# A change to a kernel

A Trainium2 kernel in raw Bass. Each change is traced through the code before it is run; then its result is given, and at the end why.

## The inputs

From the reference program:

~~~python
D_MODEL = 1024
BATCH = 1
SEQ = 128
DEPTH = 2
DEC_BATCH = 1
DEC_SEQ = 256
PAST_LEN = 128
GRID_W = 64
N_MIXERS = 2
N_CONV_LAYERS = (DEPTH + 1) // 2
N_DN_LAYERS = DEPTH // 2
D_FF = 2816
CONV_WIDTH = 31
DN_HEADS = 8
DN_DK = 128
DN_DV = 128
DN_QK = DN_HEADS * DN_DK
DN_VD = DN_HEADS * DN_DV
DN_PROJ = 2 * DN_QK + 2 * DN_VD + 4 * DN_HEADS
DN_SHORT_CONV = 3
DN_CHUNK = 64
N_MOD = 9
DEEPNORM_ALPHA = (2.0 * DEPTH) ** 0.25
DEEPNORM_BETA = (8.0 * DEPTH) ** -0.25
LN_EPS = 1e-5
kernel_name = "hybrid_conv_deltanet_flow_step"
_drawn_inputs = setup_inputs
def setup_inputs(seed: int = 0) -> dict:
    key = jax.random.key(seed)
    ks = jax.random.split(key, 32)
    f32 = jnp.float32
    nrm = lambda i, shape, s: jax.random.normal(ks[i], shape, f32) * s
    d = D_MODEL
    dt = jnp.exp(jax.random.uniform(ks[24], (N_DN_LAYERS, 2, DN_HEADS), f32, np.log(1e-3), np.log(1e-1)))
    return {
        "x_prompt": nrm(0, (BATCH, SEQ, d), 1.0),
        "x_sample": nrm(1, (DEC_BATCH, DEC_SEQ, d), 1.0),
        "state_delta": nrm(2, (DEC_BATCH, N_DN_LAYERS, 2, DN_HEADS, DN_DK, DN_DV), 0.3),
        "c": nrm(3, (DEC_BATCH, d), 1.0),
        "c_ctx": nrm(4, (d,), 1.0),
        "w_mod": nrm(5, (DEPTH, d, N_MOD * d), 0.5 * d ** -0.5),
        "b_mod": nrm(6, (DEPTH, N_MOD * d), 0.02),
        "ln_g": 1.0 + nrm(7, (DEPTH, 3, d), 0.02),
        "ln_b": nrm(8, (DEPTH, 3, d), 0.02),
        "ffn_w_in": nrm(9, (DEPTH, 2, d, 2 * D_FF), d ** -0.5),
        "ffn_w_out": nrm(10, (DEPTH, 2, D_FF, d), DEEPNORM_BETA * D_FF ** -0.5),
        "cv_w1": nrm(11, (N_CONV_LAYERS, d, 2 * d), d ** -0.5),
        "cv_b1": nrm(12, (N_CONV_LAYERS, 2 * d), 0.02),
        "cv_dw": nrm(13, (N_CONV_LAYERS, CONV_WIDTH, d), CONV_WIDTH ** -0.5),
        "cv_dwb": nrm(14, (N_CONV_LAYERS, d), 0.02),
        "cv_ln_g": 1.0 + nrm(15, (N_CONV_LAYERS, d), 0.02),
        "cv_ln_b": nrm(16, (N_CONV_LAYERS, d), 0.02),
        "cv_w2": nrm(17, (N_CONV_LAYERS, d, d), DEEPNORM_BETA * d ** -0.5),
        "cv_b2": nrm(18, (N_CONV_LAYERS, d), 0.02),
        "dn_w_in": nrm(19, (N_DN_LAYERS, d, DN_PROJ), d ** -0.5),
        "dn_conv": nrm(20, (N_DN_LAYERS, DN_SHORT_CONV, 2 * DN_QK + DN_VD), DN_SHORT_CONV ** -0.5),
        "dn_a_log": jnp.log(jax.random.uniform(ks[21], (N_DN_LAYERS, 2, DN_HEADS), f32, 1.0, 16.0)),
        "dn_dt_bias": jnp.log(jnp.expm1(dt)),
        "dn_norm_g": 1.0 + nrm(22, (N_DN_LAYERS, DN_DV), 0.02),
        "dn_w_out": nrm(23, (N_DN_LAYERS, DN_VD, d), DEEPNORM_BETA * DN_VD ** -0.5),
    }
def setup_inputs(seed=0):
    import zlib
    import numpy as np
    out = dict(_drawn_inputs(seed))
    spreads = {}
    factors = {'cv_b1': 8.0,
     'cv_dwb': 8.0,
     'cv_ln_g': 31.196,
     'cv_ln_b': 30.938,
     'cv_b2': 8.0,
     'dn_norm_g': 58.929}
    for name, (base, spread) in spreads.items():
        noise = np.random.default_rng([zlib.crc32(name.encode()), seed]).standard_normal(out[name].shape)
        drawn = base * np.exp(spread * noise) if base else spread * noise
        out[name] = __import__('jax').numpy.asarray(drawn.astype(out[name].dtype))
    for name, factor in factors.items():
        out[name] = (out[name] * factor).astype(out[name].dtype)
    return out
~~~

## The kernel

This version passes the check below. Parts that the changes do not touch are left out, as marked.

~~~python
import numpy as np
import concourse.bass as bass
from concourse import mybir
F32 = mybir.dt.float32
F32R = mybir.dt.float32r
ACT = mybir.ActivationFunctionType
ALU = mybir.AluOpType
ds = bass.ds
P = 128
D = 1024
KC = D // P
DEPTH = 2
DFF = 2816
FC = DFF // P
TP, TS = 128, 256
T = TP + TS
NT = T // P
GW = 64
TAPS = 31
H = 8
# ... lines 21 to 23 left out
RING = 4
DN_BLOCKS = 32
UNITS = (2 * FC + 3 * KC, 2 * KC + KC, 2 * FC + 3 * KC, 2 * FC + 3 * KC, DN_BLOCKS + KC, 2 * FC + 3 * KC)
UNIT0 = tuple(sum(UNITS[:s]) for s in range(6))
# ... lines 28 to 30 left out
COL_DW = 2 * P
COL_C = 3 * P + 120
# ... lines 33 to 42 stand in the diff
BASE = 1 << BASE_LEVEL
SYSTEMS = 2 * NT * H
def program(nc, x_prompt, x_sample, state_delta, c, c_ctx, w_mod, b_mod, ln_g, ln_b, ffn_w_in, ffn_w_out,
            cv_w1, cv_b1, cv_dw, cv_dwb, cv_ln_g, cv_ln_b, cv_w2, cv_b2,
            dn_w_in, dn_conv, dn_a_log, dn_dt_bias, dn_norm_g, dn_w_out,
            y_prompt, y_sample, new_state, stages=6):
    from contextlib import ExitStack
    ctx = ExitStack()
    with ctx:
# ... lines 52 to 69 left out
        cond = sb("cond", [P, KC, MOD_COLS])
        ident = sb("ident", [P, P])
        mean_w = sb("mean_w", [P, P])
# ... lines 73 to 75 left out
        square = sb("square", [P, 4, T])
        k_head = sb("k_head", [P, T])
        rstd = sb("rstd", [P, T])
        with ExitStack() as region:
            mod_raw = sb("mod_raw", [P, 4, D], F32, region)
# ... lines 81 to 111 left out
        with ExitStack() as region:
# ... lines 113 to 140 left out
            exp_a, tot, g_col, end_decay, g_decay, tot_decay, minus_beta_g, pre, soft, pos, log_a, beta = (
                sb(n, [P, NT, 2 * H], F32, region) for n in small_names)
# ... lines 143 to 149 stand in the diff
        decay = square[:, 0:2, :].rearrange("p d (t c) -> p d t c", c=P)
        q_decay = square[:, 2:4, :]
# ... lines 152 to 168 left out
        flipped = [flat4(tile)[0:SYSTEMS, 0:P * BASE // 2].rearrange("m (i b c) -> m i b c", i=BASE // 2, c=BASE) for tile in (square, h_full)]
        flipped_rows = [flat4(tile)[0:SYSTEMS, 0:P * BASE // 2].rearrange("m (i p) -> m i p", p=P) for tile in (square, h_full)]
        update = o_all[0:SYSTEMS].rearrange("m a t -> m (a t)")[:, P * BASE:P * BASE + (P // BASE) * (BASE // 2) ** 2]
        def every_other(ap, n, side):
            if len(ap.shape) == 2:
                return ap.rearrange("p (a s c) -> p a s c", s=2, c=1 << n)[:, :, side]
# ... lines 175 to 182 stand in the diff
            return bank[2 + d] if k != 1 else bank[d]
        consts = sem("consts")
# ... lines 185 to 194 left out
        mod_used = sem("mod_used")
        mod_copied = sem("mod_copied")
        mod_turned = sem("mod_turned")
        mod_ready = sem("mod_ready")
# ... lines 199 to 219 left out
        h_lo_ready = sem("h_lo_ready")
# ... lines 221 to 223 left out
        state_out = sem("state_out")
# ... lines 225 to 237 left out
        head_done = sem("head_done")
# ... lines 239 to 305 left out
        conv_lo = sem("conv_lo")
# ... lines 307 to 312 left out
        def norm_of(s):
            return s + (s > 0)
# ... lines 315 to 328 left out
        LAST_UNIT = UNIT0[stages - 1] + UNITS[stages - 1]
        def mod_col(s):
            return 72 * (s // 3) + 24 * (s % 3)
        def ffn_of(s):
# ... lines 333 to 346 stand in the diff
                if not first:
                    sp.wait_ge(w_hi_ready, u - RING + 1)
                    sp.wait_ge(w_lo_ready, u - RING + 1)
                sp.dma_start(w_raw[:, slot, 0:chunks], src).then_inc(w_in[slot], 16)
            def load_mod(g0, i, k, first=False):
                if not first:
                    sp.wait_ge(mod_used, KC * i + (KC * g0 + k - 3))
                src = w_mod[g0 // 9, k * P:(k + 1) * P, ds(i * D + g0 % 9 * D, D)]
                sp.dma_start(mod_raw[:, k % 4], src).then_inc(mod_in[k % 4], 16)
            def ffn_in_units(s, pair, eighth=0, beside=None, first=False, which=range(4)):
                wv = ffn_of(s)[0].rearrange("(k p) m -> p k m", p=P)
                for j in range(4):
                    col = (j % 2) * DFF + (j // 2) * P
                    if j in which:
                        load_unit(UNIT0[s] + 4 * pair + j, j, wv[:, :, ds(pair * (2 * P) + col, P)], first=first)
# ... lines 362 to 367 stand in the diff
                else:
                    ffn_in_units(0, 0, first=True, which=range(t - NT, t - NT + 1))
                sp.wait_ge(consts, 6)
# ... lines 371 to 378 left out
                for src, a, b in rows:
                    sp.dma_start(table[a:b, t, :], src).then_inc(table_in[t], 16)
            for g in range(MOD_FIRST):
                for k in range(KC):
                    load_mod(g, 0, k, first=(g == 0 and k < 4))
            ffn_in_units(0, 0, first=True, which=range(2, 4))
# ... lines 385 to 435 stand in the diff
                    sp.dma_start(dt_a[:, 1, :], dn_a_log[0].rearrange("d h -> (d h)").partition_broadcast(P)).then_inc(dn_small_in, 16)
                    sp.dma_start(norm_g[:, :], dn_norm_g.rearrange("a p -> p a")).then_inc(dn_small_in, 16)
                    with sp.Fori(1, DN_BLOCKS // 4) as i:
                        for j in range(4):
                            load_unit(u0 + 4 * i + j, j, wv[:, :, ds(i * (4 * P) + j * P, P)])
                    wv = dn_w_out[0].rearrange("(k p) m -> p k m", p=P)
# ... lines 442 to 445 left out
                    for h in range(H):
                        if h:
                            sp.wait_ge(state_out, 16 * h)
                        sp.wait_ge(head_done, h + 1)
                        sp.dma_start(s_old[:, :, :], s_src[:, h]).then_inc(state_in, 16)
                        sp.wait_ge(s_stored, 2 * h + 2)
# ... lines 452 to 457 stand in the diff
                sp.dma_start(y_dst[t][:, 512 * half:512 * half + 512], x_rows[:, t, 512 * half:512 * half + 512]).then_inc(out_done, 16)
            sp.wait_ge(out_done, 2 * 16 * NT)
            if stages > 4:
                sp.wait_ge(state_out, 16 * H)
        @block.gpsimd
        def _(pool):
            pool.memset(ident[:, :], 0.0).then_inc(consts, 1)
            pool.wait_ge(consts, 1)
            pool.memset(mean_w[:, :], 1.0 / D).then_inc(consts, 1)
# ... lines 467 to 471 left out
            pool.memset(cond[:, :, :], 0.0).then_inc(consts, 1)
# ... lines 473 to 477 left out
            def lower_h(k):
                for o in range(KC):
                    pool.wait_ge(h_hi_ready, KC * k + o + 1)
                    pool.tensor_tensor(h_lo[:, o], h_full[:, o % 4], h_hi[:, o].bitcast(F32), ALU.subtract).then_inc(h_lo_ready, 1)
            def sum_squares(norm):
                for j, (a, b) in enumerate(ADDS):
                    if j < 2:
                        pool.wait_ge(squared, KC * norm + 2 * j + 2)
                    else:
                        pool.wait_ge(sum_g, 3 * norm + 2)
                    pool.tensor_tensor(squares_at[a], squares_at[a], squares_at[b], ALU.add).then_inc(sum_g, 1)
            def conv_on_pool():
# ... lines 490 to 498 left out
                for o in range(KC):
                    pool.wait_ge(conv_hi, o + 1)
                    pool.tensor_tensor(h_lo[:, o], conv_full[:, o % 4], h_hi[:, o].bitcast(F32), ALU.subtract).then_inc(conv_lo, 1)
            def delta_on_pool():
# ... lines 503 to 529 left out
                for n in range(BASE_LEVEL, LEVELS):
                    b = 1 << n
                    for up in range(2):
                        part = masks[:, 2 * (n - BASE_LEVEL) + up].rearrange("p (a c) -> p a c", c=2 * b)[:, :, up * b:(up + 1) * b]
# ... lines 534 to 589 left out
        def _(act):
# ... lines 591 to 598 left out
            def squares(norm, src):
                for o in range(KC):
                    act.wait_ge(centred, KC * norm + o + 1)
                    act.activation(squares_at[o], src[:, o], ACT.Square).then_inc(squared, 1)
                act.wait_ge(var_added, norm + 1)
                act.activation(rstd[:, :], var_ps[:, 0:T], ACT.Sqrt, bias=eps[:, :]).then_inc(dev_ready, 1)
            def delta_on_scalar(u0):
# ... lines 606 to 642 left out
                def store_solved(form, half):
                    ps = bank[4 + 2 * form + half][:, 0:T].rearrange("p (c d t h) -> p d t h c", d=2, t=NT, h=H)
                    for d in range(2):
                        act.activation(base_inv[:, (form + d) % 2, d, :, :, half * (BASE // 2):(half + 1) * (BASE // 2)], ps[:, d], ACT.Copy).then_inc(base_ready, 1)
# ... lines 647 to 675 left out
                act.activation(begun[:, 3:4], eps[:, :], ACT.Copy).then_inc(head_done, 1)
                with act.Fori(0, H) as h:
# ... lines 678 to 705 left out
                    act.activation(o_all[:, ds(h, 1)], bank[6][:, 0:T].unsqueeze(1), ACT.Copy).then_inc(head_done, 1)
                act.wait_ge(head_done, H + 1)
                for h in range(H):
                    if h >= 4:
                        act.wait_ge(o_summed, h - 3)
                    act.activation(square[:, h % 4], o_all[:, h], ACT.Square).then_inc(o_squared, 1)
# ... lines 712 to 721 left out
            act.activation(cond[:, :, 0], params[:, COL_CCTX:COL_CCTX + KC], ACT.Silu).then_inc(cond_ready, 1)
            act.activation(cond[:, :, 1], params[:, COL_C:COL_C + KC], ACT.Silu).then_inc(cond_ready, 1)
# ... lines 724 to 729 left out
            for s in range(stages):
# ... lines 731 to 749 left out
                elif s == 1:
                    def row_product(o, tap):
                        n = (TAPS - 1) * o + tap - 1
                        src = glu_row[:, o, :, tap:tap + GW]
# ... lines 754 to 758 left out
                        else:
                            if n > 3:
                                act.wait_ge(tap_g, n - 3)
                            act.activation(row_prod[:, n % 4], src, ACT.Copy, scale=w).then_inc(row_tap, 1)
# ... lines 763 to 772 left out
                    for tap in range(TAPS):
                        if tap >= 4:
                            act.wait_ge(diag_used, tap - 3)
                        act.activation(diag[:, tap % 4], ident[:, :], ACT.Copy,
                                       scale=params[:, COL_DW + tap * KC + PE_CHUNK:COL_DW + tap * KC + PE_CHUNK + 1]).then_inc(diag_ready, 1)
# ... lines 778 to 784 left out
                    for o in range(KC):
                        act.wait_ge(conv_normed, o + 1)
                        if o >= 4:
                            act.wait_ge(conv_lo, o - 3)
# ... lines 789 to 804 left out
                for o in range(KC):
# ... lines 806 to 809 left out
                    if s + 1 < stages:
                        upper_h(s + 1, o)
        @block.vector
        def _(dve):
# ... lines 814 to 828 stand in the diff
                                  ALU.add).then_inc(small, 1)
            def fold(s):
                scale_of(s + 1)
                dve.wait_ge(small, 2 * s + 3)
                of_norm = lambda col: params[:, col + s * KC:col + (s + 1) * KC].unsqueeze(2).to_broadcast([P, KC, 2])
# ... lines 834 to 837 left out
            def modulate(k, o, src, scale, shift):
                if KC * k + o >= 4:
                    dve.wait_ge(h_lo_ready, KC * k + o - 3)
# ... lines 841 to 844 left out
            def deviation(norm, src, mean_there, count, meanwhile=None):
                dve.wait_ge(mean_there, count)
                for o in range(KC):
                    dve.tensor_tensor(src[:, o], src[:, o], mean_ps[:, 0:T], ALU.subtract).then_inc(centred, 1)
                for j, (a, b) in enumerate(ADDS):
                    if j < 2:
                        dve.wait_ge(squared, KC * norm + 2 * j + 6)
                    else:
                        dve.wait_ge(sum_v, 3 * norm + 2)
                    dve.tensor_tensor(squares_at[4 + a], squares_at[4 + a], squares_at[4 + b], ALU.add).then_inc(sum_v, 1)
                if meanwhile is not None:
                    meanwhile()
                dve.wait_ge(dev_ready, norm + 1)
# ... lines 858 to 863 stand in the diff
                    dve.wait_ge(sigm_ready, o + 1)
                    bias = params[:, COL_B1 + o:COL_B1 + o + 1]
# ... lines 866 to 874 left out
                def add_tap(chain, o, out, src, tap):
# ... lines 876 to 878 left out
                    if (chain, o) not in last:
                        scalars = (w, None, ALU.mult) if chain == "odd" else (w, dwb, ALU.mult, ALU.add)
                        dve.tensor_scalar(out, src, *scalars).then_inc(tap_v, 1)
                    else:
                        dve.wait_ge(tap_v, last[chain, o])
                        dve.scalar_tensor_tensor(out, src, w, out, ALU.mult, ALU.add).then_inc(tap_v, 1)
                    taps += 1
                    last[chain, o] = taps
                def tap_step(o, tap):
# ... lines 888 to 897 left out
                    if tap == TAPS - 1:
# ... lines 899 to 901 left out
                        assert taps == v_taps_done(o)
# ... lines 903 to 927 stand in the diff
                    n = 5 * first + 5 * j
# ... lines 929 to 932 left out
                    for g, a, b in GROUPS:
# ... lines 934 to 945 stand in the diff
                    dve.tensor_copy(sel_qk[:, :, :], one(2 * H, 2))
# ... lines 947 to 960 left out
                for b in range(H):
# ... lines 962 to 966 left out
                    if b == 0:
# ... lines 968 to 971 left out
                        dve.tensor_reduce(fold_b[:, :], ident[:, :].rearrange("p (b c) -> p c b", c=BASE), mybir.AxisListType.X, ALU.add).then_inc(fold_step, 1)
# ... lines 973 to 1127 left out
                dve.wait_ge(head_done, H + 1)
# ... lines 1129 to 1157 left out
                lower_w(j, j)
            for s in range(stages):
# ... lines 1160 to 1169 stand in the diff
                            dve.tensor_tensor(act_lo[:, ds(2 * pair + q, 1)], act_full[:, ds(q, 1)],
# ... lines 1171 to 1185 stand in the diff
                elif s == 4:
                    delta_on_vector(u0)
                dve.wait_ge(mod_ready, 3 * s + 3)
# ... lines 1189 to 1192 left out
                def add_gated(done, count, o, ps):
                    dve.wait_ge(done, count)
# ... lines 1195 to 1198 left out
                if is_ffn[s]:
                    v0 = u0 + 2 * FC
                    def out_body(i, units):
                        for q in range(12):
                            if q % 3 == 2:
# ... lines 1204 to 1218 stand in the diff
                    for o in range(KC):
                        add_gated(unit_used, u0 + DN_BLOCKS + o + 1, o, bank[2 + o % 2])
                        if o < KC - 1 and u0 + DN_BLOCKS + o + RING < LAST_UNIT:
                            lower_w(u0 + DN_BLOCKS + o + RING, o % RING)
                more = s + 1 < stages
# ... lines 1224 to 1240 left out
            for n in range(2 * NT):
                half, t = n // NT, n % NT
                dve.wait_ge(turned, 5 + KC + n + 1)
                dve.tensor_copy(x_rows[:, t, 512 * half:512 * half + 512], bank[n % 4][:, :]).then_inc(rows_ready, 1)
        @block.tensor
        def _(pe):
# ... lines 1247 to 1250 left out
            def unit(u, slot, ps, hi, lo, chunks, first=True, last=True):
                pe.wait_ge(w_lo_ready, u + 1)
# ... lines 1253 to 1259 stand in the diff
                    for slot, ps in slots:
# ... lines 1261 to 1297 stand in the diff
                        if j == 0:
# ... lines 1299 to 1308 stand in the diff
                def sum_squares_of(m):
                    b = SUM_ORDER[m]
# ... lines 1311 to 1412 left out
                with pe.Fori(0, H) as h:
                    pe.wait_ge(qk_ready, 2 * h + 2)
                    pe.wait_ge(head_done, h + 1)
# ... lines 1416 to 1454 left out
                    def solve(k, ready, count):
                        for d in range(2):
                            pe.wait_ge(ready, count + d)
# ... lines 1458 to 1503 left out
            for t in range(5):
# ... lines 1505 to 1507 left out
                pe.transpose(bank[t % 4][:, 0:P], table[:, t, :], ident[:, :]).then_inc(turned, 1)
# ... lines 1509 to 1518 left out
            for g in range(MOD_FIRST):
                for k in range(KC):
                    mod_slice(g, 0, k)
                turn_mod(g, 0)
            for s in range(stages):
# ... lines 1524 to 1549 stand in the diff
                        for q in range(12):
                            a, b = FFN_THIRDS[q % 3]
                            pe.wait_ge(act_lo_ready, f0 + b)
                            unit(v0 + 12 * i + q, q % RING, bank[(q // 3) % 2][:, 0:T], act_hi, act_lo, range(a, b),
# ... lines 1554 to 1611 stand in the diff
                    delta_on_tensor(u0)
                pe.wait_ge(r_summed, KC * (s + 1))
# ... lines 1614 to 1620 stand in the diff
                if n >= 4:
                    pe.wait_ge(rows_ready, n - 3)
                for o in range(4):
                    mm = pe.transpose(bank[n % 4][:, o * P:(o + 1) * P], x[:, 4 * half + o, t * P:(t + 1) * P], ident[:, :])
                mm.then_inc(turned, 1)
_INS = ['x_prompt', 'x_sample', 'state_delta', 'c', 'c_ctx', 'w_mod', 'b_mod', 'ln_g', 'ln_b', 'ffn_w_in', 'ffn_w_out',
        'cv_w1', 'cv_b1', 'cv_dw', 'cv_dwb', 'cv_ln_g', 'cv_ln_b', 'cv_w2', 'cv_b2',
# ... lines 1628 to 1643 left out
~~~

## The check

Each version is built for the chip and then run in the instruction-level simulator with its race detector on. The run must end, and the outputs must be finite and agree with the reference within bounds. A version can fail by a data race, a semaphore race, a deadlock, NaN or inf, wrong values, a read of memory that it has not written, or a refusal by the build. The simulator fills memory that was never written with NaN and refuses most reads of bytes that still belong to an earlier tile. The race detector takes semaphore waits and drains, with what follows from them, as order. Queue order serves between TensorE's matmuls and transposes, except in the row-tile case below; on another engine it does not order a compute instruction's write after an earlier compute instruction's read, whatever the distance. It also counts as data races, when nothing orders them, two engines on one PSUM bank and 32-partition quadrant, reads included; two matmuls from different row tiles of one tiling mode into one bank and quadrant; and two Pool instructions in which different Q7 cores both read or both write the same 16 partitions, the cores being counted from each operand's start partition. A wait on an engine's compute instruction covers its earlier compute instructions. Most reads of SBUF or PSUM bytes last written under another tensor's name are refused, padding included.

## Change 1, to the kernel above

~~~diff
--- before.py
+++ after.py
@@ -33,10 +33,10 @@
 COL_DNCONV = 4 * P
 COL_B1, COL_DWB, COL_CLNG, COL_CLNB, COL_B2, COL_CCTX = (4 * P + n for n in (72, 88, 96, 104, 112, 120))
 MOD_FIRST = 2
-MOD_BESIDE_IN = {0: 3, 2: 4}
-MOD_BESIDE_OUT = {3: 2}
-MOD_BESIDE_GLU = 4
-MOD_BESIDE_TAPS = 3
+MOD_BESIDE_IN = {0: 3, 2: 1}
+MOD_IN_NORM = {0: 2, 1: 2, 2: 2, 3: 1, 4: 1}
+MOD_BESIDE_GLU = 2
+MOD_IN_CONV_NORM = 2
 MOD_COLS = 32
 MW = D // 4
 BASE_LEVEL = 4
@@ -143,7 +143,7 @@
             ab_rows = sb("ab_rows", [4 * H, T], F32, region)
             ab = sb("ab", [P, NT, 4 * H], F32, region)
             carrier = sb("carrier", [P, 14], F32, region)
-        mod_rows = square[:, 0, 0:MW]
+        mod_rows = [square[:, half, 0:MW] for half in range(2)]
         lin = step_p[:, :, :, :].rearrange("p d t c -> p d (t c)")
         v_silu = v_beta[:, :, :, :].rearrange("p d t c -> p d (t c)")
         z = r
@@ -175,8 +175,8 @@
             return ap.rearrange("p t (a s c) -> p t a s c", s=2, c=1 << n)[:, :, :, side]
         bank = [ctx.enter_context(nc.psum_tensor(f"bank{n}", [P, 512], F32)) for n in range(8)]
         mean_ps, var_ps = bank[4], bank[5]
-        mod_ps = bank[6][:, 0:MW]
-        mod_turned_ps = bank[7][:, 0:2 * P]
+        mod_ps = [bank[6][:, half * MW:(half + 1) * MW] for half in range(2)]
+        mod_turned_ps = [bank[7][:, half * 2 * P:(half + 1) * 2 * P] for half in range(2)]
         def systems_ps(ps):
             return ps[:, 0:T].rearrange("p (t h c) -> p t h c", t=NT, h=H)
         def u_bank(k, d):
@@ -333,14 +333,25 @@
             return ffn_w_in[s // 3, (s % 3) // 2], ffn_w_out[s // 3, (s % 3) // 2]
         is_ffn = [s % 3 != 1 for s in range(6)]
         ffns = [sum(is_ffn[:s]) for s in range(7)]
-        mod_in_chunk = [MOD_FIRST + sum(MOD_BESIDE_IN.get(k, 0) + MOD_BESIDE_OUT.get(k, 0) + (k == 1) * (MOD_BESIDE_GLU + MOD_BESIDE_TAPS)
-                                        for k in range(s)) for s in range(6)]
-        mod_taps_chunk = mod_in_chunk[1] + MOD_BESIDE_GLU
-        mod_out_chunk = [g + MOD_BESIDE_IN.get(s, 0) for s, g in enumerate(mod_in_chunk)]
+        mod_in_chunk, mod_norm_chunk = {}, {}
+        chunk, half_of = MOD_FIRST, [0] * (9 * DEPTH)
+        for k in range(stages):
+            mod_in_chunk[k] = chunk
+            chunk += MOD_BESIDE_IN.get(k, 0)
+            if k == 1:
+                mod_conv_chunk = chunk + MOD_BESIDE_GLU
+                half_of[chunk + 1] = half_of[mod_conv_chunk + 1] = 1
+                chunk = mod_conv_chunk + MOD_IN_CONV_NORM
+            mod_norm_chunk[k] = range(chunk, chunk + MOD_IN_NORM.get(k, 0))
+            if MOD_IN_NORM.get(k, 0) == 2:
+                half_of[chunk + 1] = 1
+            chunk += MOD_IN_NORM.get(k, 0)
+        assert chunk == 9 * DEPTH
+        mod_glu = range(mod_in_chunk[1], mod_conv_chunk)
+        mod_conv = range(mod_conv_chunk, mod_conv_chunk + MOD_IN_CONV_NORM)
+        BEFORE_NORM = 4
         def in_slices(q):
             return (range(0, 2), *(range(n, n + 1) for n in range(2, KC)), range(0))[q]
-        def out_slices(s, q):
-            return range(q, q + 1) if s in MOD_BESIDE_OUT and q < KC else range(0)
         @block.sync
         def _(sp):
             def load_unit(u, slot, src, chunks=8, first=False):
@@ -362,6 +373,16 @@
                     if beside is not None:
                         for k in {3: (0, 1), 4: (2,), 5: (3,), 6: (4,), 7: (5, 6, 7)}.get(eighth + j, ()):
                             load_mod(mod_in_chunk[s], beside, k)
+            def load_norm_slices(groups, part):
+                if part == 0:
+                    for g in groups[:1]:
+                        for k in range(BEFORE_NORM, KC):
+                            load_mod(g, 0, k)
+                for g in groups[1:]:
+                    for k in range(4 * part, 4 * part + 4):
+                        load_mod(g, 0, k)
+            def load_glu_slice(m):
+                load_mod(mod_glu[0], m // KC, m % KC)
             for t in range(5):
                 if t < NT:
                     sp.dma_start(x_rows[:, t, :], x_src[t]).then_inc(x_in[t], 16)
@@ -385,51 +406,63 @@
             for s in range(stages):
                 u0 = UNIT0[s]
                 if is_ffn[s]:
-                    if s in MOD_BESIDE_IN:
-                        n = 0
-                        if s == 0:
-                            for half in range(2):
-                                ffn_in_units(s, half, 4 * half, 0, which=range(4 * half))
-                            n = 1
-                        with sp.Fori(n, MOD_BESIDE_IN[s]) as i:
+                    if s == 0:
+                        for half in range(2):
+                            ffn_in_units(s, half, 4 * half, 0, which=range(4 * half))
+                        with sp.Fori(1, MOD_BESIDE_IN[s]) as i:
                             for half in range(2):
                                 ffn_in_units(s, 2 * i + half, 4 * half, i)
-                        for pair in range(2 * MOD_BESIDE_IN[s], FC // 2):
-                            ffn_in_units(s, pair)
+                        with sp.Fori(2 * MOD_BESIDE_IN[s], FC // 2) as i:
+                            ffn_in_units(s, i)
                     else:
-                        with sp.Fori(0, FC // 2) as i:
+                        ffn_in_units(s, 0)
+                        load_norm_slices(mod_norm_chunk[s - 1], 0)
+                        ffn_in_units(s, 1, which=range(0, 2))
+                        load_norm_slices(mod_norm_chunk[s - 1], 1)
+                        ffn_in_units(s, 1, 0, 0 if s in MOD_BESIDE_IN else None, which=range(2, 4))
+                        if s in MOD_BESIDE_IN:
+                            ffn_in_units(s, 2, 4, 0)
+                        with sp.Fori(2 + (s in MOD_BESIDE_IN), FC // 2) as i:
                             ffn_in_units(s, i)
                     wv = ffn_of(s)[1].rearrange("(k p) m -> p k m", p=P)
                     with sp.Fori(0, 2) as i:
                         for q in range(12):
                             a, b = FFN_THIRDS[q % 3]
                             load_unit(u0 + 2 * FC + 12 * i + q, q % RING, wv[:, a:b, ds(i * (4 * P) + (q // 3) * P, P)], b - a)
-                            for k in out_slices(s, q):
-                                load_mod(mod_out_chunk[s], i, k)
                 elif s == 1:
                     wv = cv_w1[0].rearrange("(k p) m -> p k m", p=P)
-                    for n in range(2 * KC + 2):
-                        i, j = n // 4, n % 4
+                    def load_first(n):
+                        col = n // 4 * (2 * P) + (n % 2) * D + (n % 4 // 2) * P
+                        load_unit(u0 + n, n % RING, wv[:, :, col:col + P])
+                    def load_second(n):
+                        load_unit(u0 + 2 * KC + n, n % RING, wv2[:, :, n * P:(n + 1) * P])
+                    wv2 = cv_w2[0].rearrange("(k p) m -> p k m", p=P)
+                    for n in range(RING):
+                        load_first(n)
+                    load_norm_slices(mod_norm_chunk[0], 0)
+                    for n in (4, 5):
+                        load_first(n)
+                    load_norm_slices(mod_norm_chunk[0], 1)
+                    for n in range(6, 2 * KC + 4):
                         if n < 2 * KC:
-                            col = i * (2 * P) + (j % 2) * D + (j // 2) * P
-                            load_unit(u0 + n, j, wv[:, :, col:col + P])
-                        if n >= 2:
-                            for k in (2 * (n - 2), 2 * (n - 2) + 1):
-                                load_mod(mod_in_chunk[1], k // KC, k % KC)
-                    wv = cv_w2[0].rearrange("(k p) m -> p k m", p=P)
-                    for i in range(KC // 4):
-                        for k in range(4):
-                            load_mod(mod_taps_chunk, i, k)
-                        for j in range(4):
-                            load_unit(u0 + 2 * KC + 4 * i + j, j, wv[:, :, (4 * i + j) * P:(4 * i + j + 1) * P])
-                        for k in range(4, KC):
-                            load_mod(mod_taps_chunk, i, k)
-                    for k in range(KC):
-                        load_mod(mod_taps_chunk, MOD_BESIDE_TAPS - 1, k)
+                            load_first(n)
+                        else:
+                            load_second(n - 2 * KC)
+                        if n >= 7:
+                            load_glu_slice(n - 7)
+                    for m in range(13, KC * MOD_BESIDE_GLU):
+                        load_glu_slice(m)
+                    for k in range(BEFORE_NORM):
+                        load_mod(mod_conv[0], 0, k)
+                    for n in range(4, KC):
+                        load_second(n)
+                    load_norm_slices(mod_conv, 0)
+                    load_norm_slices(mod_conv, 1)
                 elif s == 4:
                     wv = dn_w_in[0].rearrange("(k p) m -> p k m", p=P)
                     for j in range(RING):
                         load_unit(u0 + j, j, wv[:, :, j * P:(j + 1) * P])
+                    load_norm_slices(mod_norm_chunk[3], 0)
                     sp.wait_ge(mean_ready, s)
                     sp.dma_start(w_ab[:, :, :], dn_w_in[0, :, DN_BLOCKS * P:].rearrange("(k p) m -> p k m", p=P)).then_inc(dn_small_in, 16)
                     sp.dma_start(dt_a[:, 0, :], dn_dt_bias[0].rearrange("d h -> (d h)").partition_broadcast(P)).then_inc(dn_small_in, 16)
@@ -452,6 +485,11 @@
                         sp.dma_start(s_dst[:, h], s_out[:, :, :]).then_inc(state_out, 16)
                     for o in range(RING, KC):
                         load_unit(u0 + DN_BLOCKS + o, o % RING, wv[:, :, o * P:(o + 1) * P])
+                    sp.wait_ge(state_out, 16 * H)
+                    sp.wait_ge(head_done, H + 1)
+                for g in mod_norm_chunk[s][:1]:
+                    for k in range(BEFORE_NORM):
+                        load_mod(g, 0, k)
             for n in range(2 * NT):
                 half, t = n // NT, n % NT
                 sp.wait_ge(rows_ready, n + 1)
@@ -814,15 +852,24 @@
             def lower_w(u, slot):
                 dve.wait_ge(w_hi_ready, u + 1)
                 dve.tensor_tensor(w_lo[:, slot], w_raw[:, slot], w_hi[:, slot].bitcast(F32), ALU.subtract).then_inc(w_lo_ready, 1)
-            def copy_mod(g0, i):
+            def copy_mod(g0, i, half=0):
                 dve.wait_ge(mod_used, KC * i + KC * (g0 + 1))
-                dve.tensor_copy(mod_rows, mod_ps).then_inc(mod_copied, 1)
-            def store_mod(g0, i):
+                dve.tensor_copy(mod_rows[half], mod_ps[half]).then_inc(mod_copied, 1)
+            def store_mod(g0, i, half=0):
                 dve.wait_ge(mod_turned, i + g0 + 1)
                 pairs = lambda ap: ap.rearrange("p (j e) c -> p j e c", e=2)
-                src = mod_turned_ps.rearrange("p (e j c) -> p j e c", e=2, j=4)[:, :, :, 0:2]
+                src = mod_turned_ps[half].rearrange("p (e j c) -> p j e c", e=2, j=4)[:, :, :, 0:2]
                 bias = params[:, ds(KC * i + (COL_BMOD[g0 // 9] + g0 % 9 * KC), KC)].unsqueeze(2).to_broadcast([P, KC, 2])
                 dve.tensor_tensor(pairs(mod[:, ds(KC * i + KC * g0, KC), :]), src, pairs(bias), ALU.add).then_inc(mod_ready, 1)
+            def copy_groups(groups):
+                dve.wait_ge(mod_used, KC * (groups[-1] + 1))
+                for g in groups:
+                    copy_mod(g, 0, half_of[g])
+            def store_groups(groups):
+                if groups:
+                    dve.wait_ge(mod_turned, groups[-1] + 1)
+                for g in groups:
+                    store_mod(g, 0, half_of[g])
             def scale_of(k):
                 dve.wait_ge(mod_ready, 3 * k + 2)
                 dve.tensor_scalar(scale1[:, :, :], mod[:, mod_col(k) + KC:mod_col(k) + 2 * KC, :], 1.0, None,
@@ -858,6 +905,7 @@
                 dve.reciprocal(rstd[:, :], rstd[:, :]).then_inc(rstd_ready, 1)
                 dve.wait_ge(rstd_ready, norm + 1)
             def conv_on_vector(u0):
+                copy_groups(mod_norm_chunk[0])
                 dve.wait_ge(pads_ready, 2)
                 taps, last = 0, {}
                 def glu(o):
@@ -903,25 +951,22 @@
                 for o in range(KC):
                     glu(o)
                     for j in range(V_BESIDE_GLU):
-                        if o % 2 and j == 3:
-                            copy_mod(mod_in_chunk[1], o // 2)
-                        if o % 2 == 0 and o and j == 12:
-                            store_mod(mod_in_chunk[1], o // 2 - 1)
+                        if o == 0 and j == 10:
+                            store_groups(mod_norm_chunk[0])
                         tap_step(*V_TAPS[V_BESIDE_GLU * o + j])
                         if j in (4, 9):
                             u = u0 + 2 * o + (j == 9) + RING
                             lower_w(u, u % RING)
-                beside_taps = {0: (store_mod, mod_in_chunk[1], MOD_BESIDE_GLU - 1), 20: (copy_mod, mod_taps_chunk, 0), 26: (store_mod, mod_taps_chunk, 0),
-                               38: (copy_mod, mod_taps_chunk, 1), 42: (store_mod, mod_taps_chunk, 1),
-                               56: (copy_mod, mod_taps_chunk, 2), 60: (store_mod, mod_taps_chunk, 2)}
                 for n, (o, tap) in enumerate(V_TAPS[V_BESIDE_GLU * KC:]):
-                    if n in beside_taps:
-                        take, g0, i = beside_taps[n]
-                        take(g0, i)
+                    if n == 4:
+                        copy_groups(mod_glu)
+                    if n == 12:
+                        store_groups(mod_glu)
                     tap_step(o, tap)
                 deviation(1, conv, conv_mean, 1)
                 for o in range(KC):
                     dve.tensor_tensor(conv[:, o], conv[:, o], rstd[:, :], ALU.mult).then_inc(conv_normed, 1)
+                copy_groups(mod_conv)
             def delta_on_vector(u0):
                 def short_conv(first, j, out, ps):
                     w = [params[:, ds(first + (COL_DNCONV + tap * 3 * H + j), 1)] for tap in range(3)]
@@ -934,12 +979,14 @@
                         dve.wait_ge(lin_step, n + 2 + g)
                         dve.scalar_tensor_tensor(out[:, a:b - 1], ps[:, a + 1:b], w[2], out[:, a:b - 1], ALU.mult, ALU.add).then_inc(lin_step, 1)
                     dve.wait_ge(lin_step, n + 5)
+                copy_groups(mod_norm_chunk[3])
                 with dve.Fori(0, 2 * H // 4) as i:
                     for j in range(4):
                         dve.wait_ge(unit_used, u0 + 4 * i + j + 1)
                         short_conv(4 * i, j, lin[:, j % 2], bank[j])
                         lower_w(u0 + 4 * i + j + RING, j)
                         dve.wait_ge(silu_done, 4 * i + j + 1)
+                store_groups(mod_norm_chunk[3])
                 def select(h, ahead):
                     one = lambda rows, n: (ident[0:rows, ahead:ahead + n * H].rearrange("p (n c) -> p n c", c=H)[:, :, ds(h, 1)]
                                            .to_broadcast([rows, n, P]))
@@ -1160,10 +1207,12 @@
                 u0 = UNIT0[s]
                 if is_ffn[s]:
                     f0 = FC * ffns[s]
-                    def in_pair(pair, beside=None):
+                    def in_pair(pair, beside=None, taken=()):
                         for q in range(2):
                             if q and beside is not None:
                                 copy_mod(mod_in_chunk[s], beside)
+                            if q:
+                                store_groups(taken)
                             dve.wait_ge(silu_ready, f0 + 2 * pair + q + 1)
                             dve.tensor_tensor(act_full[:, q], silu_g[:, q], bank[q][:, 0:T], ALU.mult).then_inc(act_ready, 1)
                             dve.wait_ge(act_hi_ready, f0 + 2 * pair + q + 1)
@@ -1171,15 +1220,21 @@
                                               act_hi[:, ds(2 * pair + q, 1)].bitcast(F32), ALU.subtract).then_inc(act_lo_ready, 1)
                             for j in range(2):
                                 lower_w(u0 + 4 * pair + 2 * q + j + RING, 2 * q + j)
-                    if s in MOD_BESIDE_IN:
+                    if s == 0:
                         with dve.Fori(0, MOD_BESIDE_IN[s]) as i:
                             in_pair(2 * i)
                             in_pair(2 * i + 1, i)
                             store_mod(mod_in_chunk[s], i)
-                        for pair in range(2 * MOD_BESIDE_IN[s], FC // 2):
-                            in_pair(pair)
+                        with dve.Fori(2 * MOD_BESIDE_IN[s], FC // 2) as i:
+                            in_pair(i)
                     else:
-                        with dve.Fori(0, FC // 2) as i:
+                        copy_groups(mod_norm_chunk[s - 1])
+                        in_pair(0, taken=mod_norm_chunk[s - 1])
+                        if s in MOD_BESIDE_IN:
+                            in_pair(1)
+                            in_pair(2, 0)
+                            store_mod(mod_in_chunk[s], 0)
+                        with dve.Fori(1 + 2 * MOD_BESIDE_IN.get(s, 0), FC // 2) as i:
                             in_pair(i)
                 elif s == 1:
                     conv_on_vector(u0)
@@ -1204,15 +1259,13 @@
                                 add_gated(unit_used, v0 + 12 * i + q + 1, 4 * i + q // 3, bank[(q // 3) % 2])
                             if q < units:
                                 lower_w(v0 + 12 * i + q + RING, q % RING)
-                            if s in MOD_BESIDE_OUT and q == KC:
-                                copy_mod(mod_out_chunk[s], i)
-                            if s in MOD_BESIDE_OUT and q == KC + 2:
-                                store_mod(mod_out_chunk[s], i)
                     out_body(0, 12)
                     out_body(1, 12 - RING if s == stages - 1 else 11)
                 elif s == 1:
                     for o in range(KC):
                         add_gated(y_ready, o + 1, o, y_biased[:, o % 2])
+                        if o == 3:
+                            store_groups(mod_conv)
                         if o < KC - 1 and u0 + 2 * KC + o + RING < LAST_UNIT:
                             lower_w(u0 + 2 * KC + o + RING, o % RING)
                 elif s == 4:
@@ -1253,7 +1306,7 @@
                 for n, k in enumerate(chunks):
                     mm = split_product(ps, slot, n, hi[:, k], lo[:, k], first and n == 0, last and n == len(chunks) - 1)
                 mm.then_inc(unit_used, 1)
-            def units_of_input(u, slots, ready, count):
+            def units_of_input(u, slots, ready, count, beside=()):
                 pe.wait_ge(w_lo_ready, u + 2)
                 for k in range(KC):
                     pe.wait_ge(ready, count + k + 1)
@@ -1261,37 +1314,56 @@
                         mm = split_product(ps[:, 0:T], slot, k, h_hi[:, k], h_lo[:, k], k == 0, k == KC - 1)
                         if k == KC - 1:
                             mm.then_inc(unit_used, 1)
+                    for g in beside:
+                        mod_slice(g, 0, k)
             def keep_warm(n):
                 for _ in range(n):
                     pe.matmul(bank[7][:, 0:P], mean_w[:, :], ident[:, :], start=True, stop=True)
-            def variance(norm):
+            def variance(norm, beside=()):
                 for o in range(KC):
                     pe.wait_ge(squared, KC * norm + o + 1)
-                    keep_warm(1)
+                    if o < BEFORE_NORM and beside:
+                        mod_slice(beside[0], 0, o)
+                    else:
+                        keep_warm(1)
                 for j, done in enumerate((sum_g, sum_v)):
                     pe.wait_ge(done, 3 * norm + 3)
                     mm = pe.matmul(var_ps[:, 0:T], mean_w[:, :], squares_at[4 * j], start=(j == 0), stop=(j == 1))
                 mm.then_inc(var_added, 1)
-                keep_warm(2)
+                for g in beside[:1]:
+                    for k in range(BEFORE_NORM, KC):
+                        mod_slice(g, 0, k)
+                if not beside:
+                    keep_warm(2)
                 pe.wait_ge(dev_ready, norm + 1)
-                keep_warm(10)
+                if not beside:
+                    keep_warm(10)
                 pe.wait_ge(rstd_ready, norm + 1)
                 keep_warm(10)
             def mod_slice(g0, i, k):
-                if k == 0 and not (isinstance(i, int) and g0 + i == 0):
+                half = half_of[g0 + i] if isinstance(i, int) else 0
+                if k == 0 and not isinstance(i, int):
                     pe.wait_ge(mod_copied, i + g0)
+                elif k == 0:
+                    same = [g for g in range(g0 + i) if half_of[g] == half]
+                    if same:
+                        pe.wait_ge(mod_copied, same[-1] + 1)
                 pe.wait_ge(mod_in[k % 4], i * 32 + (32 * g0 + 16 * (k // 4 + 1)))
                 for j in range(4):
-                    mm = pe.matmul(mod_ps[MOD_COLS * j:MOD_COLS * (j + 1), :], cond[:, k, :], mod_raw[:, k % 4, MW * j:MW * (j + 1)],
+                    mm = pe.matmul(mod_ps[half][MOD_COLS * j:MOD_COLS * (j + 1), :], cond[:, k, :], mod_raw[:, k % 4, MW * j:MW * (j + 1)],
                                    start=(k == 0), stop=(k == KC - 1))
                 mm.then_inc(mod_used, 1)
-            def turn_mod(g0, i):
+            def turn_mod(g0, i, stored=0):
                 if not (isinstance(i, int) and g0 + i == 0):
-                    pe.wait_ge(mod_ready, i + g0)
+                    pe.wait_ge(mod_ready, i + g0 - stored)
                 pe.wait_ge(mod_copied, i + g0 + 1)
+                half = half_of[g0 + i] if isinstance(i, int) else 0
                 for e in range(2):
-                    mm = pe.transpose(mod_turned_ps[:, e * P:(e + 1) * P], mod_rows[:, e * P:(e + 1) * P], ident[:, :])
+                    mm = pe.transpose(mod_turned_ps[half][:, e * P:(e + 1) * P], mod_rows[half][:, e * P:(e + 1) * P], ident[:, :])
                 mm.then_inc(mod_turned, 1)
+            def turn_groups(groups):
+                for n, g in enumerate(groups):
+                    turn_mod(g, 0, n)
             def delta_on_tensor(u0):
                 with pe.Fori(0, 2 * H // 4) as i:
                     for j in range(4):
@@ -1299,10 +1371,13 @@
                             units_of_input(u0 + 4 * i, ((0, bank[0]), (1, bank[1])), h_lo_ready, KC * 4)
                         elif j >= 2:
                             unit(u0 + 4 * i + j, j, bank[j][:, 0:T], h_hi, h_lo, range(KC))
+                turn_groups(mod_norm_chunk[3])
                 def turn_v(b):
                     pe.wait_ge(silu_done, 2 * H + b + 1)
                     if b >= 2:
                         pe.wait_ge(v_stored, b - 1)
+                    if b == 1:
+                        pe.wait_ge(mod_ready, mod_norm_chunk[3][-1] + 1)
                     for t in range(NT):
                         mm = pe.transpose(bank[6 + b % 2][:, t * P:(t + 1) * P], v_silu[:, b % 2, t * P:(t + 1) * P], ident[:, :])
                     mm.then_inc(v_turned, 1)
@@ -1524,26 +1599,33 @@
                 u0 = UNIT0[s]
                 if is_ffn[s]:
                     f0 = FC * ffns[s]
-                    def in_pair(pair, eighth=0, beside=None):
+                    def in_pair(pair, eighth=0, beside=None, taken=()):
                         for q in range(2):
                             for j, ps in ((2 * q, bank[q]), (2 * q + 1, bank[2 + q])):
                                 if j == 0:
-                                    units_of_input(u0 + 4 * pair, ((0, bank[0]), (1, bank[2])), h_lo_ready, KC * s)
+                                    units_of_input(u0 + 4 * pair, ((0, bank[0]), (1, bank[2])), h_lo_ready, KC * s, taken[1:])
                                 elif j >= 2:
                                     unit(u0 + 4 * pair + j, j, ps[:, 0:T], h_hi, h_lo, range(KC))
+                                if j == 2:
+                                    turn_groups(taken)
                                 if beside is not None:
                                     for k in in_slices(eighth + j):
                                         mod_slice(mod_in_chunk[s], beside, k)
                             pe.wait_ge(act_ready, f0 + 2 * pair + q + 1)
-                    if s in MOD_BESIDE_IN:
+                    if s == 0:
                         with pe.Fori(0, MOD_BESIDE_IN[s]) as i:
                             in_pair(2 * i, 0, i)
                             in_pair(2 * i + 1, 4, i)
                             turn_mod(mod_in_chunk[s], i)
-                        for pair in range(2 * MOD_BESIDE_IN[s], FC // 2):
-                            in_pair(pair)
+                        with pe.Fori(2 * MOD_BESIDE_IN[s], FC // 2) as i:
+                            in_pair(i)
                     else:
-                        with pe.Fori(0, FC // 2) as i:
+                        in_pair(0, taken=mod_norm_chunk[s - 1])
+                        if s in MOD_BESIDE_IN:
+                            in_pair(1, 0, 0)
+                            in_pair(2, 4, 0)
+                            turn_mod(mod_in_chunk[s], 0)
+                        with pe.Fori(1 + 2 * MOD_BESIDE_IN.get(s, 0), FC // 2) as i:
                             in_pair(i)
                     v0 = u0 + 2 * FC
                     with pe.Fori(0, 2) as i:
@@ -1554,58 +1636,53 @@
                                  first=(a == 0), last=(b == FC))
                             if q % 3 == 2:
                                 pe.wait_ge(r_ready, KC * s + 4 * i + q // 3 + 1)
-                            for k in out_slices(s, q):
-                                mod_slice(mod_out_chunk[s], i, k)
-                            if s in MOD_BESIDE_OUT and q == KC + 1:
-                                turn_mod(mod_out_chunk[s], i)
                 elif s == 1:
                     for i in range(KC // 2):
                         for q in range(2):
                             for j, ps in ((2 * q, bank[q]), (2 * q + 1, bank[2 + q])):
                                 if j == 0:
-                                    units_of_input(u0 + 4 * i, ((0, bank[0]), (1, bank[2])), h_lo_ready, KC * s)
+                                    units_of_input(u0 + 4 * i, ((0, bank[0]), (1, bank[2])), h_lo_ready, KC * s,
+                                                   mod_norm_chunk[0][1:] if i == 0 else ())
                                 elif j >= 2:
                                     unit(u0 + 4 * i + j, j, ps[:, 0:T], h_hi, h_lo, range(KC))
-                                if j == 1 and i:
-                                    turn_mod(mod_in_chunk[1], i - 1)
-                                for k in (2 * j, 2 * j + 1):
-                                    mod_slice(mod_in_chunk[1], i, k)
+                                if i == 0 and j == 2:
+                                    turn_groups(mod_norm_chunk[0])
+                                if i or j >= 2:
+                                    m = 4 * i + j - 2
+                                    mod_slice(mod_glu[0], m // KC, m % KC)
                             pe.wait_ge(glu_ready, 2 * i + q + 1)
                     pe.wait_ge(glu_ready, KC + 1)
-                    turn_mod(mod_in_chunk[1], MOD_BESIDE_GLU - 1)
-                    for k in range(KC):
-                        mod_slice(mod_taps_chunk, 0, k)
+                    for m in range(14, KC * MOD_BESIDE_GLU):
+                        mod_slice(mod_glu[0], m // KC, m % KC)
                     for tap in range(TAPS):
-                        if tap % 16 == 1:
-                            turn_mod(mod_taps_chunk, tap // 16)
-                        if tap % 2:
-                            mod_slice(mod_taps_chunk, 1 + tap // 16, tap % 16 // 2)
+                        if tap == 8:
+                            turn_groups(mod_glu)
                         pe.wait_ge(diag_ready, tap + 1)
                         first, final = tap == 0, tap == TAPS - 1
                         pe.matmul(bank[2][:, 0:TP], diag[:, tap % 4], glu_seq[:, PE_CHUNK, tap:tap + TP], start=first, stop=final)
                         pe.matmul(bank[3][:, 0:TS].rearrange("p (g w) -> p g w", w=GW), diag[:, tap % 4], glu_row[:, PE_CHUNK, :, tap:tap + GW],
                                   start=first, stop=final).then_inc(diag_used, 1)
-                    mod_slice(mod_taps_chunk, MOD_BESIDE_TAPS - 1, KC - 1)
                     order = [o for o in range(KC - 1) if o != PE_CHUNK] + [PE_CHUNK, KC - 1]
                     for n, o in enumerate(order):
                         if o == PE_CHUNK:
                             pe.wait_ge(tap_p, 2)
                         else:
                             if n == KC - 1:
-                                turn_mod(mod_taps_chunk, MOD_BESIDE_TAPS - 1)
-                                pe.wait_ge(mod_ready, mod_taps_chunk + MOD_BESIDE_TAPS)
+                                pe.wait_ge(mod_ready, mod_glu[-1] + 1)
                                 keep_warm(8)
                             pe.wait_ge(tap_v, v_taps_done(o))
                         if o < PE_CHUNK:
                             pe.wait_ge(tap_g, (TAPS - 1) * (o + 1))
                         mm = pe.matmul(mean_ps[:, 0:T], mean_w[:, :], conv[:, o], start=(n == 0), stop=(n == KC - 1))
                     mm.then_inc(conv_mean, 1)
-                    variance(1)
+                    variance(1, mod_conv)
                     for o in range(KC):
                         if o >= 2:
                             pe.wait_ge(y_ready, o - 1)
+                        if o == 3:
+                            turn_groups(mod_conv)
                         if o == 0:
-                            units_of_input(u0 + 2 * KC, ((0, bank[0]), (1, bank[1])), conv_lo, 0)
+                            units_of_input(u0 + 2 * KC, ((0, bank[0]), (1, bank[1])), conv_lo, 0, mod_conv[1:])
                         elif o >= 2:
                             unit(u0 + 2 * KC + o, o % RING, bank[o % 2][:, 0:T], h_hi, h_lo, range(KC))
                 elif s == 4:
@@ -1614,7 +1691,7 @@
                 pe.matmul(mean_ps[:, 0:T], mean_w[:, :], r_sum[:, :], start=True, stop=False)
                 pe.wait_ge(r_ready, KC * (s + 1) + 1)
                 pe.matmul(mean_ps[:, 0:T], mean_w[:, :], r[:, KC - 1], start=False, stop=True).then_inc(mean_ready, 1)
-                variance(norm_of(s))
+                variance(norm_of(s), mod_norm_chunk[s])
             for n in range(2 * NT):
                 half, t = n // NT, n % NT
                 pe.wait_ge(x_ready, KC * stages + 4 * half + 4)
~~~

### Trace

1. Hunks in order.
- Constants: `MOD_BESIDE_IN = {0: 3, 2: 1}`, new `MOD_IN_NORM` and `MOD_IN_CONV_NORM`, GLU share cut to 2.
- `mod_rows` becomes `square[:, 0:2]` halves. `mod_ps` becomes two halves of bank 6, `mod_turned_ps` two halves of bank 7.
- Chunk tables and `half_of`.
- SP: `load_norm_slices`, new load orders in every stage, extra waits on `state_out` and `head_done` after stage 4.
- DVE: `copy_groups`, `store_groups` and their places.
- PE: `mod_slice` inside `variance` and `units_of_input`, `turn_groups`, a `mod_ready` wait in `turn_v`.

2. Chunk table by hand. Start 2; stage 0 beside-in 2,3,4; norm 0: 5,6. Stage 1: `mod_glu` 7,8; `mod_conv` 9,10; norm 11,12. Stage 2: 13, norm 14,15. Stage 3 norm: 16. Stage 4 norm: 17. The total is 18, so `assert chunk == 9 * DEPTH` holds. `half_of` is 1 for 6, 8, 10, 12 and 15.

3. Is each chunk stored before use? `scale_of(k)` needs `3k + 2` and the gate needs `3s + 3`. Before fold to stage 1: 5 stored, 5 needed. To stage 2: 11 stored, 8 needed. To stage 3: 14 against 11. To stage 4: 16 against 14. To stage 5: 17 against 17. The gate of stage 5 needs 18, and chunk 17 is stored in `in_pair(0, taken=...)` before it. All are met.

4. Slot counts of `mod_raw`. Slice (g, k) waits for `mod_used >= 8g + k - 3`, so slice 8g+k-4 is consumed. PE waits for `mod_in[k % 4]` at `32g + 16(k // 4 + 1)`; each group adds two loads a slot. For g=10, k=5 that is 352 = 21 earlier loads and this one, 22 x 16. Only one load is in flight on each semaphore, because its predecessor has been consumed.

5. Could PE write bank 6 for a new group while DVE copies the other half? `mod_slice` of group 7 itself waits only for `same[-1] + 1` = 6, yet the copy of group 6 is count 7. Before slice 7.0, however, PE runs `turn_groups(mod_norm_chunk[0])`, whose `turn_mod` waits for `mod_copied` 7. Group 9 comes after the turn of 8 at tap 8; 11 after the turn of 10 at `o == 3`; 13 after the turn of 12; 14 after that of 13; 16 after that of 15. While the second half is accumulating, DVE is held by `dve.wait_ge(mod_used, KC * (groups[-1] + 1))`. The bank is never shared at once.

6. Accumulation bits: `start=(k == 0)` in one half clears the bits of the whole bank on that quadrant. Groups run one after another (5 ends in `variance`, 6 starts in `units_of_input`), so no open sum is cut. Finished data stays, as the Trainium skill's PSUM page says only bits are cleared.

7. Bank 7: `turn_mod(g, 0, 1)` lowers its wait by one, so the second transpose may run with the first unread. DVE starts reading only at `mod_turned >= groups[-1] + 1`. `keep_warm(8)` follows `pe.wait_ge(mod_ready, mod_glu[-1] + 1)` = 9. In delta, `turn_v(1)` uses bank 7 and now waits for `mod_ready` 17; `turn_v(0)` uses bank 6, whose copy precedes the turn. No bank race.

8. Deadlock at norm 0. SP: units 0..3, then 5.4..5.7 and 6.0..6.3, whose waits 41..48 are met inside `variance(0)`. Units 4 and 5 need units 0 and 1 lowered, which `units_of_input` needs as well. Then 6.4 waits for 49, slice 6.0, which is loaded. DVE's copy waits for 56, reached in the same call. The turn after unit 2 needs that copy; DVE's store at `o == 0`, `j == 10` needs the turn, and unit 2 does not need a later DVE step. No cycle.

9. GLU loads: PE consumes m = n - 2 after unit n, and SP issues it after unit n + 5, whose ring wait needs unit n + 1 lowered. For n=7, o=3, unit 8 is lowered in the taps of o=2. Last trip: i=3, j=3 gives m=13, then 14 and 15; SP sends 0..12, then 13..15. Counts agree.

10. Conv norm: 9.0 waits for 69 (slice 8.4). `load_second(7)` precedes 9.4, so weights are not stuck behind slices. 10.4 waits for 81, slice 10.0 in `units_of_input`. DVE waits for 88 before `add_gated`; PE turns before unit 3, the store follows `add_gated` of o=3. Stage-2 units 0..2 are lowered at o=4..6. The order is free of cycles.

11. Stage 2 pair 1: 13.0 comes after unit 7, needing unit 3 lowered. Pair 2 finishes 13.7 at j=2 of q=1, and DVE copies at q=1. Loop starts are 3 on SP, PE and DVE alike; stages 3 and 5 use 1 on PE and DVE, with SP at 2 after two written pairs. These match.

12. DVE blocks at taps n=12 until PE reaches tap 8. The old code blocked at n=42 on tap 17 and at n=26 on tap 1. The left-out Act lines decide whether eight diagonals come without further DVE taps; nothing printed makes them depend on that.

13. `mod_rows` against squares: `copy_groups` comes after DVE has waited for `dev_ready`, which follows `var_added`, hence PE's reads of `square`. The conv copy waits for `mod_used` 88, which follows all eight `conv_lo`. Reuse of a half is behind the previous `store_mod` or `store_groups`. Whether delta's Act writes `square` inside the 16-unit loop before `turn_groups` is in left-out lines.

14. `mod_raw` is in the first region, and some delta buffers are in the second, so bytes may be shared. Old mod work ended in stage 3; now 16.4..16.7 are read in stage 4's lead-in. DVE's own writes are behind `copy_groups(mod_norm_chunk[3])` (136). The `w_ab` load's own wait is for `mean_ready`, behind the waits of 16.4..16.7 on SP, and its address is not printed. Chunk 17 is loaded after `state_out` 128 and `head_done` 9, closing the printed DMA and Act users. The rest is left out.

15. Weighing: every printed count and bank closes. The riskiest access is the `mod_raw` slice in norm 3 beside stage 4's first writes; `copy_groups` closes it for DVE, while `w_ab` and Pool stay unseen. If the version fails, a data race there is likeliest. The forecast is a pass, with that reserve.

Verdict before the run: it passes the check (chance of passing: 64 in 100).

### Result

The version passed the check. It also gave the right result on a Trainium2 chip.

## Why change 1 passed

A near version failed with a data race:

~~~text
PsumBankConflict: PSUM bank conflict (core 0): DVE READ(bank6) and the earlier PE WRITE(bank6) both use PSUM bank 6, partitions 0-31, and nothing orders them: the earlier instruction is PE instruction #1870 and engine DVE is only synchronized with PE instructions through #1823.
Prior Instruction I-7511 :  PE Matmult wait:S[mod_in3]>=208 out=[dt.float32@bank6_set+256:[[512, 32], [1, 256]]] in=[dt.float32@mod_raw_set+3072:[[4096, 128], [1, 256]], dt.float32@cond_set+96:[[256, 128], [1, 32]]] start_tensor_calc=False stop_tensor_calc=False tile_size=(128, 32) tile_position=(0, 0) 
[cut]
~~~

From that version to this one:

~~~diff
--- before.py
+++ after.py
@@ -863,7 +863,10 @@
                 dve.tensor_tensor(pairs(mod[:, ds(KC * i + KC * g0, KC), :]), src, pairs(bias), ALU.add).then_inc(mod_ready, 1)
             def copy_groups(groups):
+                dve.wait_ge(mod_used, KC * (groups[-1] + 1))
                 for g in groups:
                     copy_mod(g, 0, half_of[g])
             def store_groups(groups):
+                if groups:
+                    dve.wait_ge(mod_turned, groups[-1] + 1)
                 for g in groups:
                     store_mod(g, 0, half_of[g])
@@ -1316,5 +1319,5 @@
             def keep_warm(n):
                 for _ in range(n):
-                    pe.matmul(bank[5][:, T:T + P], mean_w[:, :], ident[:, :], start=True, stop=True)
+                    pe.matmul(bank[7][:, 0:P], mean_w[:, :], ident[:, :], start=True, stop=True)
             def variance(norm, beside=()):
                 for o in range(KC):
@@ -1666,4 +1669,5 @@
                         else:
                             if n == KC - 1:
+                                pe.wait_ge(mod_ready, mod_glu[-1] + 1)
                                 keep_warm(8)
                             pe.wait_ge(tap_v, v_taps_done(o))
~~~

The fragile place is bank 6, now split in two halves. At norm 0, group 5 uses half 0 and ends inside `variance`; group 6 then accumulates into half 1 from `units_of_input`. DVE's `copy_mod(5, 0, 0)` by itself needs only `mod_used` 8 x 6 = 48, met at slice 5.7, just before PE starts on group 6. The halves are disjoint columns of one bank, and the check counts bank and quadrant; the Trainium skill's PSUM page states the same rule for the chip.

`dve.wait_ge(mod_used, KC * (groups[-1] + 1))` in `copy_groups` raises the first wait to 56, so slice 6.7 is done before any read. The next group, 7, starts after `turn_groups(mod_norm_chunk[0])`, which needs `mod_copied` 7.

The near version lacks that line. Its message shows a PE matmul with `mod_in3` >= 208 = 32 x 6 + 16, which is slice 6.3, writing `bank6_set+256`, the second half, while DVE was synchronized only through #1823 and the write is #1870. The DVE instruction is not printed; it is likely the copy of group 5. The matching wait in `store_groups` guards bank 7's two halves in the same way; no run shows a failure there.

The trace in hindsight. The forecast was right, and for the right cause. Step 5 decided it: it quoted the group wait as what holds DVE while the second half accumulates, and the near version's message confirms exactly that. Step 7 applied the same reasoning to bank 7. 

Step 15 named `mod_raw` in norm 3 as the riskiest access, though the near version broke at the place step 5 had closed. Steps 12, 13 and 14 rested on left-out lines: the Act diagonals, the users of `square` in delta, and the addresses of `w_ab` and Pool's buffers. The pass settles these for the check: no deadlock and no race was found. On the chip only a right result is known.

To carry over. When two groups are packed into halves of one PSUM bank, check that the first reader on another engine waits for the last write of the whole set of groups, not only of its own half, or that the next group's writes wait for that read; disjoint columns do not separate them.
